# A change to a kernel

A Trainium2 kernel in raw Bass. Each change is traced through the code before it is run; then its result is given, and at the end why.

## The inputs

From the reference program:

~~~python
D_MODEL = 1024
BATCH = 1
SEQ = 256
DEPTH = 2
N_MIXERS = 2
N_NSA_LAYERS = (DEPTH + 1) // 2
N_HG_LAYERS = DEPTH // 2
EPS = 1e-6
ROPE_THETA = 10000.0
NSA_HEADS = 16
NSA_KV_GROUPS = 4
NSA_HPG = NSA_HEADS // NSA_KV_GROUPS
NSA_HEAD_DIM = D_MODEL // NSA_HEADS
NSA_Q_W = NSA_HEADS * NSA_HEAD_DIM
NSA_KV_W = NSA_KV_GROUPS * NSA_HEAD_DIM
NSA_IN = 2 * NSA_Q_W + 6 * NSA_KV_W + 3 * NSA_HEADS
CMP_BLOCK = 32
CMP_STRIDE = 16
CMP_HIDDEN = 4 * NSA_HEAD_DIM
SEL_BLOCK = 64
SEL_TOPK = 16
WINDOW = 512
NSA_QBLOCK = 128
HG_EXPAND = 128
HG_HEADS = D_MODEL // HG_EXPAND
HG_KDIM = HG_EXPAND
HG_VDIM = D_MODEL // HG_HEADS
HG_K_W = HG_HEADS * HG_KDIM
HG_V_W = HG_HEADS * HG_VDIM
HG_IN = 2 * HG_K_W + 2 * HG_V_W
HG_CHUNK = 64
kernel_name = "nsa_hgrn2_interleaved_hybrid"
_drawn_inputs = setup_inputs
def setup_inputs(seed: int = 0) -> dict:
    key = jax.random.key(seed)
    ks = jax.random.split(key, 16)
    nrm = lambda k, shape: jax.random.normal(k, shape, jnp.float32)
    w = lambda k, shape, fan_in: nrm(k, shape) * fan_in ** -0.5
    hd = NSA_HEAD_DIM
    return {
        "x": nrm(ks[0], (BATCH, SEQ, D_MODEL)),
        "norm_w": 1.0 + 0.01 * nrm(ks[1], (DEPTH, D_MODEL)),
        "nsa_w_in": w(ks[2], (N_NSA_LAYERS, D_MODEL, NSA_IN), D_MODEL),
        "nsa_pe_k": 0.02 * nrm(ks[3], (N_NSA_LAYERS, CMP_BLOCK, hd)),
        "nsa_pe_v": 0.02 * nrm(ks[4], (N_NSA_LAYERS, CMP_BLOCK, hd)),
        "nsa_wk1": w(ks[5], (N_NSA_LAYERS, CMP_BLOCK * hd, CMP_HIDDEN), CMP_BLOCK * hd),
        "nsa_wk2": w(ks[6], (N_NSA_LAYERS, CMP_HIDDEN, hd), CMP_HIDDEN),
        "nsa_wv1": w(ks[7], (N_NSA_LAYERS, CMP_BLOCK * hd, CMP_HIDDEN), CMP_BLOCK * hd),
        "nsa_wv2": w(ks[8], (N_NSA_LAYERS, CMP_HIDDEN, hd), CMP_HIDDEN),
        "nsa_w_out": w(ks[9], (N_NSA_LAYERS, NSA_Q_W, D_MODEL), NSA_Q_W),
        "hg_w_in": w(ks[10], (N_HG_LAYERS, D_MODEL, HG_IN), D_MODEL),
        "hg_lb_logits": 0.5 * nrm(ks[11], (DEPTH, HG_K_W)),
        "hg_norm": 1.0 + 0.01 * nrm(ks[12], (N_HG_LAYERS, HG_V_W)),
        "hg_w_out": w(ks[13], (N_HG_LAYERS, HG_V_W, D_MODEL), HG_V_W),
        "final_norm": 1.0 + 0.01 * nrm(ks[14], (D_MODEL,)),
    }
def setup_inputs(seed=0):
    import zlib
    import numpy as np
    out = dict(_drawn_inputs(seed))
    spreads = {}
    factors = {'norm_w': 6.819,
     'nsa_pe_k': 8.0,
     'nsa_pe_v': 32.893,
     'hg_norm': 60.462,
     'final_norm': 33.144}
    for name, (base, spread) in spreads.items():
        noise = np.random.default_rng([zlib.crc32(name.encode()), seed]).standard_normal(out[name].shape)
        drawn = base * np.exp(spread * noise) if base else spread * noise
        out[name] = __import__('jax').numpy.asarray(drawn.astype(out[name].dtype))
    for name, factor in factors.items():
        out[name] = (out[name] * factor).astype(out[name].dtype)
    return out
~~~

## The kernel

This version passes the check below. Parts that the changes do not touch are left out, as marked.

~~~python
from contextlib import ExitStack
import numpy as np
import concourse.bass as bass
from concourse import mybir
P = 128
D = 1024
S = 256
KT = D // P
TT = S // P
UW = 512
H, G, R, HD = 16, 4, 4, 64
CB, CS, NC, NP_ = 32, 16, 15, 32
CH = 256
HH = 8
EPS = 1e-6
NEG = -1e30
NQ = 4
IDLE = (5, 1)
LEVELS = [1, 2, 4, 8, 16, 32, 64]
F32 = mybir.dt.float32
FR = mybir.dt.float32r
BF16 = mybir.dt.bfloat16
U8 = mybir.dt.uint8
ALU = mybir.AluOpType
ACT = mybir.ActivationFunctionType
AX = mybir.AxisListType
NSA_Q, NSA_KC, NSA_KS, NSA_KW, NSA_GL, NSA_Z = 0, 1024, 1536, 2048, 2560, 2608
UNITS = [("nsa", NSA_KS), ("nsa", NSA_KC), ("nsa", NSA_KW), ("nsa", NSA_Q), ("nsa", NSA_Q + UW),
         ("nsa", NSA_Z), ("nsa", NSA_Z + UW), ("nsa_out", 0), ("nsa_out", UW),
         ("hg", 2048), ("hg", 2560), ("hg", 1024), ("hg", 0), ("hg", 1536), ("hg", 512),
         ("hg", 3072), ("hg", 3584), ("hg_out", 0), ("hg_out", UW)]
U_KS, U_KC, U_KW, U_Q0, U_Q1, U_Z0, U_Z1, U_O0, U_O1 = range(9)
V_V0, V_V1, V_F0, V_Q0, V_F1, V_Q1, V_Z0, V_Z1, V_O0, V_O1 = range(9, 19)
NRAW = 2
NS = 4
S_BANKS = (2, 3, 4, 5)
PT_BANKS = (7, 1)
ITEMS = [(0, gp, 2 * gp + g2, rp, None) for gp in range(2) for rp in range(2) for g2 in range(2)]
ITEMS += [(1, gp, 2 * gp + g2, rp, b) for gp in range(2) for rp in range(2) for b in range(2)
          for g2 in range(2)]
NI = len(ITEMS)
NPAIR = NI // 2
JOBS = [(i, gp) for i in range(2) for gp in range(2)]
PAIR_JOB = [JOBS.index(ITEMS[2 * m][:2]) for m in range(NPAIR)]
JOB_LAST = [max(m for m in range(NPAIR) if PAIR_JOB[m] == j) for j in range(4)]
Z_GROUPS = [("pb", u, m2) for u in (U_Z0, U_Z1) for m2 in range(2)]
Z_BANKS = (6, 0, 6, 6)
Z_LAG = 2
Z_ORDER = [(V_Z0, 0), (V_Z1, 0), (V_Z0, 1), (V_Z1, 1)]
STEPS_L = ["diag"] + LEVELS
LAST_LV = len(LEVELS)
RECT_LV = (LAST_LV - 2, LAST_LV - 1)
ORDER = 'HHHAHAHHBAHBABCBCCrDCDgDgDEEEExFGFFKFIgkIgKkIKpJIKLxpkppgqkgqgsqqsszzzztagztzssbzzststzzzszcsvvvvsttzssztzavvtstztvvststsvvbttssoovvvttsocsstsvvvttsstvvtottvvvvtovvooo'
HT_BANKS = ((4, 5, 6, 7), (0, 1, 4, 5))
H_ORDER = 'aaaabbhhbbcccchhddedeeefffFfFFdFFFQFFQQQQQQQGGGGGGGRGRRRRRRRllllzzllllzllllzzzllllzllllzllllzllllzzllzllzozozxxzyyoommmyymnnnsrrsnrsrs'
CMP_BANKS = ((1, 1, 7), (7, 6, 1))
ACT_TURNS = (4, 7, 10, 11, 12, 13, 16, 19, 22)
def schedule():
    out = []
    def add(*step, banks=()):
        out.append((step, tuple(banks)))
    add("idle", 0)
# ... lines 63 to 122 left out
def bank_key(step):
    if step[0] in ("pa", "pb"):
        return step[:3]
    if step[0] == "pv":
        return ("pv", PAIR_JOB[step[1]])
    return step
SCHEDULE = schedule()
# ... lines 130 to 143 left out
USES, LAST = bank_uses()
UNIT_FIRST, UNIT_LAST = {}, {}
# ... lines 146 to 149 left out
def split_places():
    places, before = ({}, {}), 0
    for u in range(2, len(UNITS)):
        free, used = UNIT_LAST[u - 2], UNIT_FIRST[u]
        for q in range(NQ):
            before = n = max(before, min(used - 1, free + SPREAD[u][q]))
            assert n < used
            places[0].setdefault(n, []).append((u, q))
            places[1].setdefault(min(used - 1, n + LAG.get(u, 2)), []).append((u, q))
    return places
HEAD = [part for q in range(4) for t in range(TT)
        for part in (("w", 2 * q + t), ("h", t, 2 * q), ("h", t, 2 * q + 1))]
H_RANK = {part[1:]: n + 1 for n, part in enumerate(part for part in HEAD if part[0] == "h")}
def split_count(u, kk):
    return kk + 1 if u == 0 else KT + NQ * (u - 1) + kk // 2 + 1
SPREAD = {U_KW: (0, 3, 0, 1), U_Q0: (2, 8, 0, 4), U_Q1: (10, 32, 13, 64), U_Z0: (0, 1, 1, 11), U_Z1: (0, 2, 9, 14), U_O0: (11, 21, 6, 40), U_O1: (40, 67, 77, 91), V_V0: (1, 0, 1, 3), V_V1: (0, 0, 9, 18), V_F0: (24, 8, 20, 30), V_Q0: (0, 0, 20, 39), V_F1: (1, 0, 0, 0), V_Q1: (0, 30, 0, 20), V_Z0: (0, 0, 0, 5), V_Z1: (0, 11, 26, 49), V_O0: (0, 0, 4, 0), V_O1: (6, 1, 5, 20)}
GATED_LAG = 7
CMP_LAG = 8
GATED_AT = [max(LAST[("pv", job)], LAST[Z_GROUPS[-1]] + job) for job in range(4)]
LAG = {U_O0: 3, U_O1: 4, V_Z0: 2, U_Z0: 3, U_Q1: 9, V_O1: 1, V_Q0: 8, V_F1: 7, V_Z1: 3, V_F0: 6, V_V1: 3, U_Z1: 4, U_KW: 2, U_Q0: 11, V_V0: 1, V_O0: 3, V_Q1: 4}
SPLIT_HI_AT, SPLIT_LO_AT = split_places()
def program(nc, t_in, out):
    with ExitStack() as ctx:
        def sb(name, shape, dt=F32, scope=ctx):
            return scope.enter_context(nc.sbuf_tensor(name, shape, dt))
        raw = sb("raw", [P, NRAW, KT, UW])
        w_hi = sb("w_hi", [P, 2, KT, UW], FR)
# ... lines 177 to 180 left out
        g_row = sb("g_row", [P, D])
# ... lines 182 to 195 left out
        stat = sb("stat", [P, 3, 5, TT])
# ... lines 197 to 251 left out
        y_hg = sb("y_hg", [P, TT, D], F32, hg)
        attd = y_hg[:, 1].rearrange("p (t h q) -> p t h q", t=TT, h=HH)
        junk = sb("junk", [P, D], BF16, hg)
        hg.close()
        bank = [ctx.enter_context(nc.psum_tensor(f"bank{b}", [P, 512], F32)) for b in range(8)]
        def sem(name):
            return ctx.enter_context(nc.semaphore(name))
# ... lines 259 to 283 left out
        sumsq = sem("sumsq")
        root = sem("root")
        rp_zero = sem("rp_zero")
        x_g = sem("x_g")
# ... lines 288 to 314 left out
        y_lo = sem("y_lo")
        lb_v = sem("lb_v")
        lb_e = sem("lb_e")
        f_lin = sem("f_lin")
        k_lin = sem("k_lin")
        q_f = sem("q_f")
        qk_up = sem("qk_up")
        ft_up = sem("ft_up")
        z_g = sem("z_g")
        o_sq = sem("o_sq")
        o_sum = sem("o_sum")
        o_root = sem("o_root")
        o_rstd = sem("o_rstd")
        o_norm = sem("o_norm")
        done_row = sem("done_row")
        done_right = sem("done_right")
        out_done = sem("out_done")
        def wait_full(eng, key):
            b, k = USES[key]
            eng.wait_ge(filled[b], k + 1)
        def wait_taken(eng, key):
            b, k = USES[key]
            eng.wait_ge(drained[b], k + 1)
        def taken(key):
            return drained[USES[key][0]]
        def bk(key):
            return bank[USES[key][0]]
        def wait_residual(eng, u, t):
            wait_taken(eng, ("pa", u, t))
            wait_taken(eng, ("pa", u + 1, t))
        def wait_unit_used(eng, u):
            wait_full(eng, bank_key(SCHEDULE[UNIT_LAST[u]][0]))
        def wait_pv(eng, it):
            m = it // 2
            if m == JOB_LAST[PAIR_JOB[m]]:
                wait_full(eng, ("pv", PAIR_JOB[m]))
            else:
                eng.wait_ge(pv_done, m + 1 - sum(j < m for j in JOB_LAST))
        def z_rows(group):
            return zT[:, 2 * group:2 * group + 2].rearrange("p k s -> p (k s)")
        def cmp_part(i, part):
            return s_c[:, i].rearrange("p (a e n) -> p a e n", e=2, n=CS)[:, :, part]
        def bc(ap, n, at):
            shape = list(ap.shape)
            return ap.unsqueeze(at).broadcast_to(shape[:at] + [n] + shape[at:])
        def level_totals(s, hh):
            hs = slice(4 * hh, 4 * hh + 4)
            if s == 1:
                return fg[:, hs]
            n = 4 * S // s
            at = HH * (S - 2 * S // s) + n * hh
            return ft[:, at:at + n].rearrange("p (h n) -> p h n", h=4)
        def later(ap, s):
            return ap.rearrange("p (b u s) -> p b u s", u=2, s=s)[:, :, 1]
        def totals(s, hh):
            return level_totals(s, hh).rearrange("p h (b u) -> p h b u", u=2)
        def q_half(u, e):
            h0 = 8 * (u - U_Q0)
            return q2[:, h0:h0 + 8].rearrange("p (h e) s -> p h e s", e=2)[:, :, e]
        def prob_slot(it):
            return (it + 2) % (NS + 1)
        def scale_item(pool, it):
            pool.wait_ge(scale_d, it + 1)
            nb = 4 if ITEMS[it][0] == 0 else 2
            v = lambda ap: ap.rearrange("p (a b) -> p a b", a=nb)
            pb_ = prob[:, prob_slot(it)]
            nc.gpsimd.tensor_tensor(v(pb_), v(pb_), bc(scl[:, it, 0:nb], 512 // nb, 2),
                                    ALU.mult).then_inc(scaled, 1)
        def split_parts(u, q):
            if u not in (U_Z0, U_Z1):
                sl = slice(2 * q, 2 * q + 2)
                return [(w_hi[:, u % 2, sl], raw[:, u % NRAW, sl], w_lo[:, u % 2, sl])]
            tile = lambda w, kk: w[:, u % 2, kk].rearrange("p (r g d) -> p r g d", r=R, d=HD)
            return [(tile(w_hi, kk), raw[:, u % NRAW, kk].rearrange("p (g r d) -> p r g d", r=R, d=HD), tile(w_lo, kk))
                    for kk in (2 * q, 2 * q + 1)]
        CONST_LOADS = [(rope_c[:], t_in["c_rope_c"]), (c_mask[:], t_in["c_mask"]),
# ... lines 391 to 394 left out
        N_CONST = len(CONST_LOADS)
        STAGED = {0: 4, 4: 6, 8: 7}
        STAGE = [(U_KS, 0), (U_KS, 1), (U_KW, 0), (U_KW, 1), (U_Q0, 0), (U_Q0, 1), (U_Q1, 0), (U_Q1, 1)]
        block = ctx.enter_context(nc.Block())
        def load_w1(eng, kv):
            w = t_in["w1" + kv].rearrange("(a j d) h -> a d j h", a=2, d=HD)
            for a in range(2):
                eng.dma_start(w1[a * HD:(a + 1) * HD], w[a]).then_inc(w1_in["kv".index(kv)], 16)
        @block.sync
        def _(sp):
            for u, (kind, col) in enumerate(UNITS):
                if u == 1:
                    sp.dma_start(rope[:], t_in["c_rope"]).then_inc(rope_in, 16)
                if u == NRAW:
                    for dst, src in CONST_LOADS:
                        sp.dma_start(dst, src).then_inc(const_in, 16)
                if u == NRAW + 1:
                    sp.dma_start(wg[:], t_in["nsa"][:, NSA_GL:NSA_Z].rearrange("(k p) n -> p k n", p=P)).then_inc(wg_in, 16)
                    load_w1(sp, "k")
                if u >= NRAW:
                    sp.wait_ge(lo_done, split_count(u - NRAW, KT - 1))
                dst = raw[:, u % NRAW]
                w = t_in[kind][:, col:col + UW]
                if kind == "nsa_out":
                    w = w.rearrange("(gp g2 r d) n -> g2 d gp r n", gp=2, g2=2, r=R)
                    for g2 in range(2):
                        for gp in range(2):
                            sp.dma_start(dst[g2 * HD:(g2 + 1) * HD, gp * R:(gp + 1) * R], w[g2][:, gp]).then_inc(raw_in[u % NRAW], 16)
                    continue
                w = w.rearrange("(k p) n -> p k n", p=P)
                if u == 0:
                    for kk in range(KT):
                        for t, part in {0: ((0, 0),), 1: ((1, 0),), 4: ((0, 1), (1, 1))}.get(kk, ()):
                            half = slice(part * UW, (part + 1) * UW)
                            sp.dma_start(x[:, t, half], t_in["x"][t * P:(t + 1) * P, half]).then_inc(x_in[t][part], 16)
                        sp.dma_start(dst[:, kk], w[:, kk]).then_inc(first_in[kk], 16)
                    continue
                for half in range(2):
                    landed = second_in[half] if u == 1 else raw_in[u % NRAW]
                    sp.dma_start(dst[:, 4 * half:4 * half + 4], w[:, 4 * half:4 * half + 4]).then_inc(landed, 16)
            for t in range(TT):
                sp.wait_ge(done_row, t + 1)
                sp.dma_start(out[t * P:(t + 1) * P, 0:UW], y_hg[:, t, 0:UW]).then_inc(out_done, 16)
            sp.wait_ge(out_done, 32 * TT)
        def raw_count(u):
            return 16 * sum(4 if UNITS[m][0] == "nsa_out" else 2 for m in range(u % NRAW, u + 1, NRAW) if m >= NRAW)
        @block.tensor
        def _(pe):
            def mm(o, lhsT, rhs, start, stop):
                return nc.tensor.matmul(o, lhsT, rhs, start=start, stop=stop, skip_group_check=True)
            def parts(u, kk):
                pe.wait_ge(lo_done, split_count(u, kk))
            def act_ready(L, t, u):
                if u in (U_O0, U_O1):
                    pe.wait_ge(y_lo, 2 * t + 2)
                elif u in (V_O0, V_O1):
                    for q in range(2):
                        wait_taken(pe, ("yT", t, q))
                else:
                    for q in range(2 if L else 4):
                        wait_taken(pe, ("hT", L, t, q))
            for n, (step, banks) in enumerate(SCHEDULE):
# ... lines 457 to 492 left out
                    two = (2 * sl, 2 * sl + 1)
                    hi = [h_hi[:, kk, t * P:(t + 1) * P] for kk in two]
                    for j, kk in enumerate(two):
                        pe.wait_ge(hi_done, split_count(u, kk))
                        pe.wait_ge(h0_hi, H_RANK[t, kk])
                        mm(ps[:], hi[j], w_hi[:, u, kk], kk == 0, False)
                    for j, kk in enumerate(two):
                        parts(u, kk)
                        mm(ps[:], hi[j], w_lo[:, u, kk], False, False)
                        wait_taken(pe, ("hT", 0, t, kk // 2))
                        m = mm(ps[:], h_lo[:, kk, t * P:(t + 1) * P], w_hi[:, u, kk], False, kk == KT - 1)
                elif kind == "pa":
                    _, u, t, sl = step
                    if sl == 0:
                        act_ready(0 if u <= U_O1 else 1, t, u)
                    for kk in (2 * sl, 2 * sl + 1):
                        parts(u, kk)
                        hi = h_hi[:, kk, t * P:(t + 1) * P]
                        mm(ps[:], hi, w_hi[:, u % 2, kk], kk == 0, False)
                        mm(ps[:], hi, w_lo[:, u % 2, kk], False, False)
                        m = mm(ps[:], h_lo[:, kk, t * P:(t + 1) * P], w_hi[:, u % 2, kk], False, kk == KT - 1)
                elif kind == "pb":
                    _, u, m2, sl = step
                    if m2 == 0 and sl == 0:
                        for t in range(TT):
                            act_ready(0 if u <= U_O1 else 1, t, u)
                    j = 2 * m2 + sl // 2
                    for kk in range(4 * (sl % 2), 4 * (sl % 2) + 4):
                        parts(u, kk)
                        o = ps[:, (j % 2) * S:(j % 2 + 1) * S]
                        cols = lambda w: w[:, u % 2, kk, j * P:(j + 1) * P]
                        mm(o, cols(w_hi), h_hi[:, kk], kk == 0, False)
                        mm(o, cols(w_hi), h_lo[:, kk], False, False)
                        m = mm(o, cols(w_lo), h_hi[:, kk], False, kk == KT - 1)
# ... lines 527 to 674 left out
        HI_KEYS = [step for step, _ in SCHEDULE if step[0] == "yT" or step[:2] == ("hT", 1)]
        def squares(act, norm, t):
            unused = sq[:] if norm == 0 else xn_1 if (norm, t) == (1, 0) else junk[:]
            nc.scalar.activation(unused, x[:, t], ACT.Square, accum_out=stat[:, norm, 0, t:t + 1]).then_inc(sumsq, 1)
            act.wait_ge(sumsq, TT * norm + t + 1)
            act.wait_ge(eps_set, 1)
            nc.scalar.activation(stat[:, norm, 1, t:t + 1], stat[:, norm, 0, t:t + 1], ACT.Sqrt,
                                 scale=1.0 / D, bias=eps_t[:]).then_inc(root, 1)
        @block.scalar
        def _(act):
            def split_hi(u, quarters=range(NQ)):
                if u >= 2:
                    wait_unit_used(act, u - 2)
                if u >= NRAW:
                    act.wait_ge(raw_in[u % NRAW], raw_count(u))
                for q in quarters:
                    if u == 1:
                        act.wait_ge(second_in[q // 2], 16)
                    for dst, src, _ in split_parts(u, q):
                        m = nc.scalar.activation(dst, src, ACT.Copy)
                    m.then_inc(hi_done, 1)
            def h0_hi_part(t, kk):
                wait_full(act, ("hT", 0, t, kk // 2))
                ps = bk(("hT", 0, t, kk // 2))
                nc.scalar.activation(h_hi[:, kk, t * P:(t + 1) * P], ps[:, kk % 2 * P:(kk % 2 + 1) * P], ACT.Copy,
                                     scale=g_cols[:, kk:kk + 1]).then_inc(h0_hi, 1)
            def gated_hi(job):
                i, gp = JOBS[job]
                half = (slice(None), slice(4 * gp, 4 * gp + 4), slice(i * P, (i + 1) * P))
                wait_taken(act, ("pv", job))
                wait_full(act, Z_GROUPS[-1])
                nc.scalar.activation(h_hi[half], zT[half], ACT.Copy).then_inc(y_hi, 1)
# ... lines 707 to 711 left out
            for n, (step, _) in enumerate(SCHEDULE):
                kind, key = step[0], bank_key(step)
                if LAST.get(key) == n:
                    ps = bk(key)
                    if step == ("hT", 0, 0, 0):
                        for part in HEAD:
                            if part[0] == "h":
                                h0_hi_part(*part[1:])
                            else:
                                kk = part[1]
                                act.wait_ge(first_in[kk], 16)
                                nc.scalar.activation(w_hi[:, 0, kk], raw[:, 0, kk], ACT.Copy).then_inc(hi_done, 1)
                        split_hi(1)
                        squares(act, 0, 0)
                        act.wait_ge(root, 1)
                        squares(act, 0, 1)
                        nc.scalar.activation(ident_b[:], ident[:], ACT.Copy).then_inc(idents, 1)
                    elif kind == "yT" or (kind == "hT" and step[1] == 1):
                        t, q = (step[2], step[3]) if kind == "hT" else (step[1], step[2])
                        wait_full(act, key)
                        nc.scalar.activation(h_hi[:, 4 * q:4 * q + 4, t * P:(t + 1) * P],
                                             ps[:].rearrange("p (k s) -> p k s", k=4), ACT.Copy).then_inc(taken_hi, 1)
                    elif kind == "stage":
                        j = step[1]
# ... lines 736 to 738 left out
                        if u in (U_KS, U_KW):
                            nc.scalar.activation(k2[:, 0, (U_KS, U_KW).index(u), :, cols],
                                                 ps[:].rearrange("p (k s) -> p k s", k=4), ACT.Copy).then_inc(r_hi, 1)
                        else:
                            for e in range(2):
# ... lines 744 to 746 left out
                    elif kind == "cmp1":
                        if step[1]:
                            wait_full(act, ("cmpT", 0))
                        wait_full(act, key)
                        nc.scalar.activation(hid[:], ps[:, 0:CH], ACT.Copy).then_inc(taken(key), 1)
                        if step[1] == 0:
                            load_w1(act, "v")
# ... lines 754 to 760 left out
                    elif kind == "glT":
                        wait_full(act, key)
                        nc.scalar.activation(gate[:], ps[:, 0:TT * 48].rearrange("p (t c) -> p t c", t=TT), ACT.Copy).then_inc(taken(key), 1)
                    elif kind == "kcT":
                        wait_full(act, key)
                        nc.scalar.activation(kc_t[:], ps[:, 0:P], ACT.Copy).then_inc(taken(key), 1)
                    elif kind == "sc":
                        wait_full(act, key)
                        nc.scalar.activation(s_c[:, step[1]], ps[:], ACT.Copy).then_inc(taken(key), 1)
                        if step[1] == 0:
                            act.wait_ge(lb_v, 1)
# ... lines 772 to 775 left out
                    elif kind == "pcT":
                        wait_full(act, key)
                        nc.scalar.activation(p_ct[:, step[1]], ps[:], ACT.Copy).then_inc(taken(key), 1)
                    elif kind == "pt" and step[1] in ACT_TURNS:
                        it = step[1]
                        wait_pv(act, it - 4)
                        wait_full(act, key)
                        nc.scalar.activation(prob_t[:, it % 4], ps[:], ACT.Copy).then_inc(taken(key), 1)
                    elif kind == "s":
                        it = step[1]
# ... lines 786 to 795 left out
                    elif kind == "pb" and step[1] in (U_Z0, U_Z1):
                        group = Z_GROUPS.index(key)
                        act.wait_ge(z_scaled, group + 1)
                        nc.scalar.activation(ps[:], z_rows(group), ACT.Tanh, scale=0.5).then_inc(z_tanh, 1)
                    elif kind == "pa" and step[1] in (V_V0, V_V1):
                        u, t = step[1], step[2]
                        wait_full(act, key)
                        nc.scalar.activation(v_hg[:, t, (u - V_V0) * UW:(u - V_V0 + 1) * UW], ps[:], ACT.Copy).then_inc(taken(key), 1)
                    elif kind == "pb" and step[1] in (V_F0, V_F1, V_Q0, V_Q1):
                        u, m2 = step[1], step[2]
# ... lines 806 to 810 left out
                    elif kind == "pa" and step[1] in (V_Z0, V_Z1):
                        u, t = step[1], step[2]
                        wait_full(act, key)
                        nc.scalar.activation(z_hg[:, t, (u - V_Z0) * UW:(u - V_Z0 + 1) * UW], ps[:], ACT.Silu).then_inc(taken(key), 1)
                    elif kind == "lev" and step[1] in RECT_LV:
                        _, lv, hh, c = step
# ... lines 817 to 826 left out
                        for e in range(2 * (lv == RECT_LV[-1])):
# ... lines 828 to 831 left out
                            nc.scalar.activation(attn[rows, c, 4 * hh:4 * hh + 4, rows], attd[rows, c, 4 * hh:4 * hh + 4],
                                                 ACT.Copy).then_inc(halves_set, 1)
                    elif kind == "lev" and step[1] == LAST_LV:
                        _, lv, hh, c = step
                        wait_full(act, key)
                        nc.scalar.activation(attn[0:HD, c, 4 * hh:4 * hh + 4, HD:P],
                                             ps[0:HD, 0:4 * HD].rearrange("p (h t) -> p h t", h=4), ACT.Copy).then_inc(taken(key), 1)
                    elif kind == "cross":
                        hh = step[1]
                        wait_full(act, key)
                        nc.scalar.activation(attx[:, 4 * hh:4 * hh + 4], ps[:].rearrange("p (h t) -> p h t", h=4), ACT.Copy).then_inc(taken(key), 1)
                    elif kind == "o":
                        _, c, hh = step
                        o = 2 * c + hh
                        wait_full(act, key)
                        sq = fg[:].rearrange("p h s -> p (h s)")[:, o * 512:(o + 1) * 512]
                        nc.scalar.activation(sq, ps[:], ACT.Square).then_inc(o_sq, 1)
                        if hh == 1:
                            act.wait_ge(o_sum, 2 * c + 2)
                            nc.scalar.activation(ostat[:, c, 1], ostat[:, c, 0], ACT.Sqrt, scale=1.0 / P, bias=eps_t[:]).then_inc(o_root, 1)
                    if key == ("pb", U_KC, 1):
                        act.wait_ge(wg_in, 16)
                        nc.scalar.activation(wg_hi[:], wg[:], ACT.Copy).then_inc(wg_hi_d, 1)
                        act.wait_ge(const_in, 16 * N_CONST)
                        nc.scalar.activation(tri_b[:], tri, ACT.Copy).then_inc(idents, 1)
                    if key == ("pb", V_F0, 0):
                        act.wait_ge(levels_in, 16)
                        for e in range(2):
                            rows = slice(e * HD, (e + 1) * HD)
                            nc.scalar.activation(l_mask[rows], l_land[rows, 0:len(LEVELS) - 1, rows], ACT.Copy).then_inc(masks_cast, 1)
                    if key == ("pa", U_O1, 0):
                        wait_residual(act, U_O0, 0)
                        squares(act, 1, 0)
                        act.wait_ge(y_lo, 4)
                    if key == ("pa", U_O1, 1):
                        act.wait_ge(root, TT + 1)
                        wait_residual(act, U_O0, 1)
                        squares(act, 1, 1)
                    if kind == "pa" and step[1] == V_O0:
                        t = step[2]
                        wait_taken(act, key)
                        st = lambda k: stat[:, 2, k, t:t + 1]
                        nc.scalar.activation(junk[:, 0:UW], x[:, t, 0:UW], ACT.Square, accum_out=st(3)).then_inc(act_step, 1)
                        act.wait_ge(act_step, 2 + 2 * t)
                        nc.scalar.activation(st(4), st(3), ACT.Identity, scale=1.0 / D, bias=eps_t[:]).then_inc(act_step, 1)
                    if kind == "pa" and step[1] == V_O1:
                        t = step[2]
                        wait_taken(act, key)
                        nc.scalar.activation(junk[:, UW:D], x[:, t, UW:D], ACT.Square, accum_out=st(0)).then_inc(sumsq, 1)
                        act.wait_ge(sumsq, 2 * TT + t + 1)
                        act.wait_ge(act_step, 3 + 2 * t)
                        nc.scalar.activation(st(1), st(0), ACT.Sqrt, scale=1.0 / D, bias=st(4)).then_inc(root, 1)
                        right = y_hg[:, t, UW:D]
                        act.wait_ge(rstd, TT * 2 + t + 1)
                        act.wait_ge(x_g, 2 * t + 2)
                        nc.scalar.activation(right, right, ACT.Copy, scale=st(2)).then_inc(done_right, 1)
                        act.wait_ge(done_right, t + 1)
                        act.dma_start(out[t * P:(t + 1) * P, UW:D], right).then_inc(out_done, 16)
                for job in range(4):
                    if n == GATED_AT[job]:
                        gated_hi(job)
                for u, q in SPLIT_HI_AT.get(n, []):
                    split_hi(u, [q])
        @block.vector
        def _(dve):
            steps = [0]
            def step_(ins):
                ins.then_inc(vec_step, 1)
                steps[0] += 1
            def settled():
                dve.wait_ge(vec_step, steps[0])
            V = nc.vector
            def split_lo(u, quarters=range(NQ)):
                for q in quarters:
                    dve.wait_ge(hi_done, split_count(u, 2 * q))
                    for hi, src, lo in split_parts(u, q):
                        m = V.tensor_tensor(lo, src, hi.bitcast(F32), ALU.subtract)
                    m.then_inc(lo_done, 1)
            def gated_lo(job):
                i, gp = JOBS[job]
                half = (slice(None), slice(4 * gp, 4 * gp + 4), slice(i * P, (i + 1) * P))
                dve.wait_ge(y_hi, job + 1)
                V.tensor_tensor(h_lo[half], zT[half], h_hi[half].bitcast(F32), ALU.subtract).then_inc(y_lo, 1)
            def norm(nrm, t, dst, g_n, sig):
                dve.wait_ge(root, TT * nrm + t + 1)
                V.reciprocal(stat[:, nrm, 2, t:t + 1], stat[:, nrm, 1, t:t + 1]).then_inc(rstd, 1)
                dve.wait_ge(rstd, TT * nrm + t + 1)
                dve.wait_ge(g_in[g_n], 16)
                V.scalar_tensor_tensor(dst, x[:, t], stat[:, nrm, 2, t:t + 1], g_row[:], ALU.mult, ALU.mult).then_inc(sig, 1)
            def item_scale(it):
                i, gp, g, rp_, br = ITEMS[it]
# ... lines 923 to 933 left out
            def cmp_probs(i):
# ... lines 935 to 948 left out
                settled()
                V.tensor_tensor(sc, sc, hi, ALU.subtract).then_inc(cmp_scaled, 1)
            V.memset(eps_t[:], EPS).then_inc(eps_set, 1)
            V.memset(rp[:, 0, 0:S], 0.0).then_inc(rp_zero, 1)
            V.memset(ones, 1.0).then_inc(ones_set, 1)
            V.memset(flat[HD:P, :, :, :, NC:CS], 0.0).then_inc(flat_zero, 1)
            dve.wait_ge(ident_in, 16)
            V.tensor_tensor(fold[:], ident[:, 0:HD], ident[:, HD:P], ALU.add).then_inc(fold_set, 1)
            wait_full(dve, ("gc",))
            V.tensor_copy(g_cols[:], bk(("gc",))[:, 0:KT]).then_inc(taken(("gc",)), 1)
            wait_taken(dve, ("gc",))
            def h0_lo_part(t, kk):
                hk = ("hT", 0, t, kk // 2)
                dve.wait_ge(h0_hi, H_RANK[t, kk | 1])
                part = (slice(None), kk, slice(t * P, (t + 1) * P))
                m = V.scalar_tensor_tensor(h_lo[part], bk(hk)[:, kk % 2 * P:(kk % 2 + 1) * P], g_cols[:, kk:kk + 1],
                                           h_hi[part].bitcast(F32), ALU.mult, ALU.subtract)
                if kk % 2:
                    m.then_inc(taken(hk), 1)
            def rstd_diag(t):
                dve.wait_ge(root, t + 1)
                V.reciprocal(stat[:, 0, 2, t:t + 1], stat[:, 0, 1, t:t + 1]).then_inc(rstd, 1)
                dve.wait_ge(rstd, t + 1)
                dve.wait_ge(ident_in, 16)
                V.tensor_scalar(diag[:, t], ident[:], stat[:, 0, 2, t:t + 1], None, ALU.mult).then_inc(diag_set, 1)
            for n, (step, _) in enumerate(SCHEDULE):
                kind, key = step[0], bank_key(step)
                if LAST.get(key) == n:
# ... lines 977 to 998 left out
                    elif kind == "pa" and step[1] in (U_KS, U_KW, U_Q0, U_Q1):
# ... lines 1000 to 1018 left out
                        if is_k:
                            V.scalar_tensor_tensor(b_[:, :, hf:HD], xin[:, :, 0:hf], rs, bc(si[:, hf:HD], nh, 1), ALU.mult,
                                                   ALU.mult).then_inc(r_ab, 1)
                            V.tensor_scalar(v_tok[:, t, (U_KS, U_KW).index(u)].rearrange("p g d -> p (g d)"), ps[:, G * HD:UW],
                                            rs, None, ALU.mult).then_inc(taken(key), 1)
                        else:
                            V.scalar_tensor_tensor(b_[:, :, hf:HD], xin[:, :, 0:hf], rs, bc(si[:, hf:HD], nh, 1), ALU.mult,
                                                   ALU.mult).then_inc(taken(key), 1)
                    elif kind == "stage":
# ... lines 1028 to 1031 left out
                        if u in (U_KS, U_KW):
                            br = (U_KS, U_KW).index(u)
                            V.tensor_tensor(k2[:, 1, br, :, cols], ps[:].rearrange("p (k s) -> p k s", k=4),
                                            k2[:, 0, br, :, cols].bitcast(F32), ALU.subtract).then_inc(taken(key), 1)
                        else:
                            for e in range(2):
# ... lines 1038 to 1094 left out
                    elif kind == "scT":
# ... lines 1096 to 1098 left out
                        V.tensor_tensor(sc, ps[:].rearrange("p (a n) -> p a n", n=NP_)[:, :, 0:CS], bc(c_mask[:, i, 0:CS], H, 1),
                                        ALU.add).then_inc(taken(key), 1)
                        wait_taken(dve, key)
                        step_(V.tensor_reduce(cst[:, i, 0], sc, AX.X, ALU.max, negate=True))
                        settled()
                        V.tensor_tensor(sc, sc, bc(cst[:, i, 0], CS, 2), ALU.add).then_inc(cmp_v, 1)
                    elif kind == "s":
                        it = step[1]
# ... lines 1107 to 1121 left out
                    elif kind == "pv":
                        job = key[1]
                        i, gp = JOBS[job]
                        half = (slice(None), slice(4 * gp, 4 * gp + 4), slice(i * P, (i + 1) * P))
                        wait_full(dve, key)
                        for zk in Z_GROUPS[2 * gp:2 * gp + 2]:
                            wait_taken(dve, zk)
                        V.scalar_tensor_tensor(zT[half], ps[:].rearrange("p (k s) -> p k s", k=4), 0.5, zT[half], ALU.mult,
                                               ALU.mult).then_inc(taken(key), 1)
                        if job == 3:
                            gated_lo(job)
                    elif kind == "pa" and step[1] in (U_O0, U_O1, V_O0, V_O1):
                        u, t = step[1], step[2]
                        c = (u - (U_O0 if u <= U_O1 else V_O0)) * UW
                        wait_full(dve, key)
                        V.tensor_tensor(x[:, t, c:c + UW], x[:, t, c:c + UW], ps[:], ALU.add).then_inc(taken(key), 1)
                        if u in (V_O0, V_O1):
                            wait_taken(dve, key)
                            dve.wait_ge(g_in[3], 16)
                            V.tensor_tensor(y_hg[:, t, c:c + UW], x[:, t, c:c + UW], g_row[:, c:c + UW], ALU.mult).then_inc(x_g, 1)
                        if u == V_O1:
                            dve.wait_ge(root, TT * 2 + t + 1)
                            V.reciprocal(stat[:, 2, 2, t:t + 1], stat[:, 2, 1, t:t + 1]).then_inc(rstd, 1)
                            dve.wait_ge(rstd, TT * 2 + t + 1)
                            dve.wait_ge(x_g, 2 * t + 2)
                            V.tensor_scalar(y_hg[:, t, 0:UW], y_hg[:, t, 0:UW], stat[:, 2, 2, t:t + 1], None, ALU.mult).then_inc(done_row, 1)
                    elif kind == "pb" and step[1] in (V_F0, V_F1) and step[2] == 1:
                        hh = int(step[1] == V_F1)
                        for m2 in range(2):
                            wait_taken(dve, ("pb", step[1], m2))
                        for h in range(4 * hh, 4 * hh + 4):
                            m = V.tensor_scalar(fg[:, h], fg[:, h], lb[:, 5, h:h + 1], lb[:, 4, h:h + 1], ALU.mult, ALU.add)
                        m.then_inc(f_lin, 1)
                        dve.wait_ge(f_lin, hh + 1)
                        V.tensor_scalar(kb[:, 4 * hh:4 * hh + 4], fg[:, 4 * hh:4 * hh + 4], -1.0, 1.0, ALU.mult, ALU.add).then_inc(k_lin, 1)
                        for lv, s in enumerate(LEVELS):
                            if lv:
                                dve.wait_ge(ft_up, 7 * hh + lv)
                            tt = totals(s, hh)
                            V.tensor_tensor(level_totals(2 * s, hh), tt[:, :, :, 0], tt[:, :, :, 1], ALU.mult).then_inc(ft_up, 1)
                    elif kind == "lev":
# ... lines 1163 to 1193 left out
                    elif kind == "o":
                        _, c, hh = step
                        o = 2 * c + hh
                        ys = y_hg[:, c, hh * UW:(hh + 1) * UW]
                        sq = fg[:].rearrange("p h s -> p (h s)")[:, o * 512:(o + 1) * 512]
                        dve.wait_ge(o_sq, o + 1)
                        V.tensor_reduce(ostat[:, c, 0, 4 * hh:4 * hh + 4], sq.rearrange("p (h v) -> p h v", h=4), AX.X, ALU.add).then_inc(o_sum, 1)
                        dve.wait_ge(z_g, Z_ORDER.index((V_Z0 + hh, c)) + 1)
                        V.tensor_tensor(ys, ps[:], z_hg[:, c, hh * UW:(hh + 1) * UW], ALU.mult).then_inc(taken(key), 1)
                        if hh == 1:
                            dve.wait_ge(o_root, c + 1)
                            V.reciprocal(ostat[:, c, 2], ostat[:, c, 1]).then_inc(o_rstd, 1)
                            dve.wait_ge(o_rstd, c + 1)
                            for half in range(2):
                                wait_taken(dve, ("o", c, half))
                                y4 = y_hg[:, c, half * UW:(half + 1) * UW].rearrange("p (h v) -> p h v", h=4)
                                V.tensor_tensor(y4, y4, bc(ostat[:, c, 2, 4 * half:4 * half + 4], P, 2), ALU.mult).then_inc(o_norm, 1)
                    if key == ("pa", V_V1, 1):
                        dve.wait_ge(lb_e, 1)
                        for ins in (lambda: V.tensor_tensor(lb[:, 0], lb[:, 1], lb[:, 2], ALU.add),
                                    lambda: V.reciprocal(lb[:, 3], lb[:, 0]),
                                    lambda: V.tensor_tensor(lb[:, 1:3], lb[:, 1:3], bc(lb[:, 3], 2, 1), ALU.mult),
                                    lambda: V.tensor_tensor(lb[:, 3], lb[:, 1], lb[:, 2], ALU.add),
                                    lambda: V.tensor_tensor(lb[:, 4], lb[:, 3], lb[:, 1], ALU.subtract),
                                    lambda: V.tensor_scalar(lb[:, 5], lb[:, 4], -1.0, 1.0, ALU.mult, ALU.add)):
                            step_(ins())
                            settled()
                    if key == ("pa", U_O1, 0):
                        norm(1, 0, xn_1, 2, normed)
                    if key == ("pa", U_O1, 1):
                        norm(1, 1, y_hg[:, 1], 2, normed)
                for i in range(TT):
                    if n == LAST[("scT", i)] + CMP_LAG:
# ... lines 1227 to 1230 left out
                for group, zk in enumerate(Z_GROUPS):
                    if n == LAST[zk] + Z_LAG:
                        dve.wait_ge(z_tanh, group + 1)
                        V.scalar_tensor_tensor(z_rows(group), bk(zk)[:], 1.0, z_rows(group), ALU.add, ALU.mult).then_inc(taken(zk), 1)
                for u, q in SPLIT_LO_AT.get(n, []):
                    split_lo(u, [q])
        @block.gpsimd
        def _(pool):
            GP = nc.gpsimd
# ... lines 1240 to 1242 left out
            for n, (step, _) in enumerate(SCHEDULE):
                kind, key = step[0], bank_key(step)
                if LAST.get(key) == n:
                    if kind == "pa" and step[1] in (U_KS, U_KW, U_Q0, U_Q1):
# ... lines 1247 to 1257 left out
                        if is_k:
                            twice = lambda ap: bc(ap.rearrange("p (g d) -> p g d", d=HD), 2, 2)
                            GP.tensor_tensor(r.rearrange("p (g u d) -> p g u d", u=2, d=HD), twice(rp[:, 0, 0:w]),
                                             twice(rp[:, 1, 0:w]), ALU.add).then_inc(r_sum, 1)
                        else:
                            GP.tensor_tensor(r, rp[:, 0], rp[:, 1], ALU.add).then_inc(r_sum, 1)
                    elif kind == "pt":
                        it = step[1]
# ... lines 1266 to 1270 left out
                        if it + NS == NI - 1:
                            pool.wait_ge(z_scaled, 4)
                            pool.dma_start(g_row[:], row(t_in["norm_w"][1])).then_inc(g_in[2], 16)
                    elif kind == "pb" and step[1] in (V_F0, V_F1) and step[2] == 1:
                        if step[1] == V_F1:
                            pool.wait_ge(masks_cast, 2)
                            GP.memset(attn[:, :, :, 0:HD], 0.0).then_inc(attn_zero, 1)
                    elif kind == "pa" and step[1] in (V_Z0, V_Z1):
# ... lines 1279 to 1281 left out
                        zs = z_hg[:, t, (u - V_Z0) * UW:(u - V_Z0 + 1) * UW]
                        GP.tensor_tensor(zs, zs, g_row[:, (u - V_Z0) * UW:(u - V_Z0 + 1) * UW], ALU.mult).then_inc(z_g, 1)
                        if u == V_Z1 and t == 1:
                            pool.wait_ge(z_g, 4)
                            pool.dma_start(g_row[:], row(t_in["final_norm"])).then_inc(g_in[3], 16)
                    if key == ("hT", 1, 1, 1):
                        wait_full(pool, key)
                        pool.wait_ge(normed, TT)
                        pool.dma_start(l_land, t_in["c_levels"]).then_inc(levels_in, 16)
                        pool.dma_start(g_row[:], row(t_in["hg_norm"])).then_inc(g_in[1], 16)
def shape_constants():
    f = np.float32
    half = HD // 2
    inv = (f(10000.0) ** (-np.arange(half, dtype=f) / f(half))).astype(f)
    def table(pos, scale):
        ang = pos.astype(f)[:, None] * inv[None, :]
        co, si = np.cos(ang), np.sin(ang)
        return np.concatenate([co, co], 1) * f(scale), np.concatenate([-si, si], 1) * f(scale)
# ... lines 1300 to 1305 left out
    rope_c = np.tile(np.stack(c, 1), (G, 1, 1)).astype(f)
# ... lines 1307 to 1315 left out
def kernel(x, norm_w, nsa_w_in, nsa_pe_k, nsa_pe_v, nsa_wk1, nsa_wk2, nsa_wv1, nsa_wv2, nsa_w_out,
# ... lines 1317 to 1332 left out
    t_in = {k[3:]: nc.dram_tensor(k, v.shape, mybir.dt.from_np(v.dtype), kind="ExternalInput").ap() for k, v in arrays.items()}
    t_in["ident"] = t_in["c_ident"]
    out = nc.dram_tensor("out", (S, D), F32, kind="ExternalOutput").ap()
# ... lines 1336 to 1339 left out
~~~

## The check

Each version is built for the chip and then run in the instruction-level simulator with its race detector on. The run must end, and the outputs must be finite and agree with the reference within bounds. A version can fail by a data race, a semaphore race, a deadlock, NaN or inf, wrong values, a read of memory that it has not written, or a refusal by the build. The simulator fills memory that was never written with NaN and refuses most reads of bytes that still belong to an earlier tile.

## Change 1, to the kernel above

~~~diff
--- before.py
+++ after.py
@@ -16,6 +16,7 @@
 NEG = -1e30
 NQ = 4
 IDLE = (5, 1)
+LEFT = 640
 LEVELS = [1, 2, 4, 8, 16, 32, 64]
 F32 = mybir.dt.float32
 FR = mybir.dt.float32r
@@ -327,6 +328,7 @@
         o_rstd = sem("o_rstd")
         o_norm = sem("o_norm")
         done_row = sem("done_row")
+        res_put = sem("res_put")
         done_right = sem("done_right")
         out_done = sem("out_done")
         def wait_full(eng, key):
@@ -434,7 +436,7 @@
                     sp.dma_start(dst[:, 4 * half:4 * half + 4], w[:, 4 * half:4 * half + 4]).then_inc(landed, 16)
             for t in range(TT):
                 sp.wait_ge(done_row, t + 1)
-                sp.dma_start(out[t * P:(t + 1) * P, 0:UW], y_hg[:, t, 0:UW]).then_inc(out_done, 16)
+                sp.dma_start(out[t * P:(t + 1) * P, 0:LEFT], y_hg[:, t, 0:LEFT]).then_inc(out_done, 16)
             sp.wait_ge(out_done, 32 * TT)
         def raw_count(u):
             return 16 * sum(4 if UNITS[m][0] == "nsa_out" else 2 for m in range(u % NRAW, u + 1, NRAW) if m >= NRAW)
@@ -505,10 +507,13 @@
                     _, u, t, sl = step
                     if sl == 0:
                         act_ready(0 if u <= U_O1 else 1, t, u)
+                    onto = key == ("pa", V_O1, 1)
+                    if onto and sl == 0:
+                        pe.wait_ge(res_put, 1)
                     for kk in (2 * sl, 2 * sl + 1):
                         parts(u, kk)
                         hi = h_hi[:, kk, t * P:(t + 1) * P]
-                        mm(ps[:], hi, w_hi[:, u % 2, kk], kk == 0, False)
+                        mm(ps[:], hi, w_hi[:, u % 2, kk], kk == 0 and not onto, False)
                         mm(ps[:], hi, w_lo[:, u % 2, kk], False, False)
                         m = mm(ps[:], h_lo[:, kk, t * P:(t + 1) * P], w_hi[:, u % 2, kk], False, kk == KT - 1)
                 elif kind == "pb":
@@ -876,17 +881,20 @@
                         nc.scalar.activation(st(4), st(3), ACT.Identity, scale=1.0 / D, bias=eps_t[:]).then_inc(act_step, 1)
                     if kind == "pa" and step[1] == V_O1:
                         t = step[2]
-                        wait_taken(act, key)
-                        nc.scalar.activation(junk[:, UW:D], x[:, t, UW:D], ACT.Square, accum_out=st(0)).then_inc(sumsq, 1)
+                        if t == 0:
+                            wait_taken(act, key)
+                        else:
+                            wait_full(act, key)
+                        nc.scalar.activation(junk[:, UW:D], ps[:] if t else x[:, t, UW:D], ACT.Square, accum_out=st(0)).then_inc(sumsq, 1)
                         act.wait_ge(sumsq, 2 * TT + t + 1)
                         act.wait_ge(act_step, 3 + 2 * t)
                         nc.scalar.activation(st(1), st(0), ACT.Sqrt, scale=1.0 / D, bias=st(4)).then_inc(root, 1)
-                        right = y_hg[:, t, UW:D]
+                        right = y_hg[:, t, LEFT:D]
                         act.wait_ge(rstd, TT * 2 + t + 1)
                         act.wait_ge(x_g, 2 * t + 2)
                         nc.scalar.activation(right, right, ACT.Copy, scale=st(2)).then_inc(done_right, 1)
                         act.wait_ge(done_right, t + 1)
-                        act.dma_start(out[t * P:(t + 1) * P, UW:D], right).then_inc(out_done, 16)
+                        act.dma_start(out[t * P:(t + 1) * P, LEFT:D], right).then_inc(out_done, 16)
                 for job in range(4):
                     if n == GATED_AT[job]:
                         gated_hi(job)
@@ -1134,17 +1142,21 @@
                         u, t = step[1], step[2]
                         c = (u - (U_O0 if u <= U_O1 else V_O0)) * UW
                         wait_full(dve, key)
-                        V.tensor_tensor(x[:, t, c:c + UW], x[:, t, c:c + UW], ps[:], ALU.add).then_inc(taken(key), 1)
+                        whole = key == ("pa", V_O1, 1)
+                        if not whole:
+                            V.tensor_tensor(x[:, t, c:c + UW], x[:, t, c:c + UW], ps[:], ALU.add).then_inc(taken(key), 1)
                         if u in (V_O0, V_O1):
-                            wait_taken(dve, key)
+                            if not whole:
+                                wait_taken(dve, key)
                             dve.wait_ge(g_in[3], 16)
-                            V.tensor_tensor(y_hg[:, t, c:c + UW], x[:, t, c:c + UW], g_row[:, c:c + UW], ALU.mult).then_inc(x_g, 1)
+                            V.tensor_tensor(y_hg[:, t, c:c + UW], ps[:] if whole else x[:, t, c:c + UW], g_row[:, c:c + UW],
+                                            ALU.mult).then_inc(x_g, 1)
                         if u == V_O1:
                             dve.wait_ge(root, TT * 2 + t + 1)
                             V.reciprocal(stat[:, 2, 2, t:t + 1], stat[:, 2, 1, t:t + 1]).then_inc(rstd, 1)
                             dve.wait_ge(rstd, TT * 2 + t + 1)
                             dve.wait_ge(x_g, 2 * t + 2)
-                            V.tensor_scalar(y_hg[:, t, 0:UW], y_hg[:, t, 0:UW], stat[:, 2, 2, t:t + 1], None, ALU.mult).then_inc(done_row, 1)
+                            V.tensor_scalar(y_hg[:, t, 0:LEFT], y_hg[:, t, 0:LEFT], stat[:, 2, 2, t:t + 1], None, ALU.mult).then_inc(done_row, 1)
                     elif kind == "pb" and step[1] in (V_F0, V_F1) and step[2] == 1:
                         hh = int(step[1] == V_F1)
                         for m2 in range(2):
@@ -1208,6 +1220,9 @@
                                 wait_taken(dve, ("o", c, half))
                                 y4 = y_hg[:, c, half * UW:(half + 1) * UW].rearrange("p (h v) -> p h v", h=4)
                                 V.tensor_tensor(y4, y4, bc(ostat[:, c, 2, 4 * half:4 * half + 4], P, 2), ALU.mult).then_inc(o_norm, 1)
+                    if key == ("yT", 1, 1):
+                        wait_taken(dve, ("o", 1, 1))
+                        V.tensor_copy(bk(("pa", V_O1, 1))[:], x[:, 1, UW:D]).then_inc(res_put, 1)
                     if key == ("pa", V_V1, 1):
                         dve.wait_ge(lb_e, 1)
                         for ins in (lambda: V.tensor_tensor(lb[:, 0], lb[:, 1], lb[:, 2], ALU.add),
~~~

### Trace

1. Hunks in the diff's order.
 - `LEFT = 640`: a column split point.
 - `res_put`: a new semaphore.
 - Sync output DMA: columns 0:640 of `y_hg[:, t]` in place of 0:512.
 - Tensor "pa": for `("pa", V_O1, 1)` a wait on `res_put`, and the `kk == 0` start flag is dropped.
 - Scalar V_O1: for t = 1, `wait_full` replaces `wait_taken` and Square reads `ps[:]` (the PSUM bank) in place of `x`; the right part becomes 640:1024.
 - Vector "pa": for `("pa", V_O1, 1)` the residual add, its `taken` increment and its wait go, and the multiply by `g_row` reads `ps[:]`; the scale covers 0:640.
 - Vector after `("yT", 1, 1)`: a copy of `x[:, 1, UW:D]` into that bank, incrementing `res_put`.

2. Does the 640 split leave a column unwritten or written twice? For t = 0 and 1, DVE scales `y_hg[:, t, 0:LEFT]` in place and ACT scales `y_hg[:, t, LEFT:D]`, which are 640 and 384 columns, disjoint. DVE's scale now reads columns 512:640, which its own V_O1 multiply wrote; `dve.wait_ge(x_g, 2 * t + 2)` precedes it. At t = 1 the value is 4, which is all four multiplies. ACT waits for the same count. The sync DMA reads 0:640 after `done_row` t+1, and ACT's DMA reads 640:1024 after `done_right` t+1. `out_done` gets 4 × 16 = 64 = 32 × TT. The split holds.

3. Is the residual's source final when it is copied? `x[:, 1, UW:D]` is last changed by the add for `("pa", U_O1, 1)`; the printed V_O1 add for t = 1 is now skipped. `norm(1, 1, ...)` comes after that add, and `("yT", 1, 1)` lies far later. The same DVE stream carries semaphore waits, such as `wait_residual` feeding `root` and then `norm`, so the add completed long before. The copy reads settled data.

4. Is the copy legal, and is the bank free? It is a VectorE write of fp32 into PSUM, 512 columns, one bank, which is allowed. `wait_taken(dve, ("o", 1, 1))` covers DVE's own earlier read, and ACT's Square of an "o" bank precedes that through `o_sq`. The bank number and previous user of `("pa", V_O1, 1)` come from `schedule` and `bank_uses`, which are left out; the new wait suggests `("o", 1, 1)`, but this is not printed. PE waits for `res_put` at 1 before `sl == 0`, so the copy is complete before the first matmul. The ordering of copy and matmuls closes.

5. Will the first matmul add to the copied residual? With `kk == 0 and not onto` false, all 24 matmuls of this group have start False. The Trainium skill's PSUM page says a VectorE write does not set the written bits: such a matmul adds where an earlier matmul left the bit set and overwrites where it is clear. It also says that a start clears bits over the whole 2 KiB bank on the written quadrants. So the residual survives in all 512 columns only if the previous user left all 512 bits set. If that user is an "o" step with four heads of 128 columns, a start on every head would leave bits only in the last 128 columns, and the residual would be lost in 384. A start on the first head alone would leave all set. The "o" matmuls lie in lines 527 to 674, left out. This is a serious but undecided risk of wrong values.

6. Does the missing `taken` increment starve a wait? For the removed drain at t = 1, the printed waiter was ACT's `wait_taken(act, key)`, which is now `wait_full` for t = 1. At t = 0 the increment and wait both remain. DVE's own wait is guarded by `if not whole`. `V_O1` at t = 1 is the last output group, and no printed line waits for its drain. No deadlock shows here; a later user of the bank would be in `schedule`, left out.

7. Are the sums right at t = 1, given the residual is in the bank? ACT's `st(0)` accumulates squares of `ps` over 512 columns, and `st(4)` carries the first half from V_O0: `sumsq` 2·2+1+1 = 6 and `act_step` 3+2 = 5 are as before. The multiply takes one PSUM input and one SBUF input, which is legal on VectorE. The arithmetic matches the old form.

8. What orders the two readers of that bank? Scalar, t = 1: `wait_full(act, key)` then `activation(junk[:, UW:D], ps[:] ..., ACT.Square ...)`. Vector, t = 1: `wait_full(dve, key)`, `dve.wait_ge(g_in[3], 16)`, then `tensor_tensor(y_hg..., ps[:], g_row...)`. Both are released by the same `filled` count. `g_in[3]` is a DMA of `final_norm` issued after the four `z_g` products, and orders nothing against ACT's Square.

9. Could some other semaphore order them? Square increments `sumsq`, on which only ACT waits; then Sqrt increments `root`, which DVE awaits only after its multiply. DVE's multiply increments `x_g`, which ACT awaits only after its Square. So neither read precedes the other. Both cover 128 partitions and 512 columns, which is every quadrant of one bank.

10. Do two reads matter? The Trainium skill's PSUM page says ScalarE reading together with VectorE reading one bank and quadrant raises `PSUM_COLLISION`, with wrong data for the readers. The version before had no such pair here: ACT read `x` after DVE's drain. Elsewhere the printed code orders such reads: "o" has DVE wait for `o_sq`, and `h0_lo_part` waits for `H_RANK[t, kk | 1]`, so that for an even kk DVE holds until ACT has also read the other half of that bank. That wait is more than the data alone needs, and agrees with a rule per bank. Step 8's question therefore ends in an unordered access by two engines to one bank.

11. Weighing. The split, counts, copy ordering and arithmetic hold. Two hazards remain: the unordered ACT and DVE reads of the `("pa", V_O1, 1)` bank, which the printed lines show on every schedule, and the inherited written bits, which hang on unprinted lines. The first is met while the program runs, before outputs are compared. The forecast is a PSUM bank conflict, with lost residual as the next likeliest fault; a pass needs a detector that lets two reads share a bank, and bits set in all columns.

Verdict before the run: it fails with a data race (chance of passing: 36 in 100).

### Result

The version failed with a data race.

~~~text
PsumBankConflict: PSUM bank conflict (core 0): Activation READ(bank3) and the earlier DVE READ(bank3) both use PSUM bank 3, partitions 0-31, and nothing orders them: the earlier instruction is DVE instruction #418 and engine Activation is only synchronized with DVE instructions through #416.
Prior Instruction I-4532 : DVE TensorTensor wait:S[g_in3]>=16 out=[dt.float32@y_hg_set+1536:[[2048, 128], [1, 512]]] in=[dt.float32@bank3_set:[[512, 128], [1, 512]], dt.float32@g_row_set+512:[[1024, 128], [1, 512]]] op=AluOpType.mult  update:S[x_g]++1
Current Instruction I-3655 : ACT Activation wait:S[filled3]>=15 out=[dt.bfloat16@junk_set+512:[[1024, 128], [1, 512]], dt.float32@stat_set+21:[[30, 128], [1, 1]]] in=[dt.float32@bank3_set:[[512, 128], [1, 512]], 0, 1, 0] func=ActivationFunctionType.Square  update:S[sumsq]++1
~~~

## Trying a fix

Steps 8 to 10 already found this fault: bank 3 is the bank of `("pa", V_O1, 1)`, DVE instruction #418 is the multiply by `g_row`, and ACT's `Square`, released by `filled3>=15`, knows DVE only through #416. DVE must wait for `sumsq`, as "o" does with `o_sq`.

~~~diff
--- before.py
+++ after.py
@@ -1149,4 +1149,6 @@
                             if not whole:
                                 wait_taken(dve, key)
+                            else:
+                                dve.wait_ge(sumsq, 2 * TT + t + 1)
                             dve.wait_ge(g_in[3], 16)
                             V.tensor_tensor(y_hg[:, t, c:c + UW], ps[:] if whole else x[:, t, c:c + UW], g_row[:, c:c + UW],
~~~

The count is 6: two squares for each of three norms, all on ACT, so the sixth is the Square that reads the bank. That Square waits only for `filled`, so no cycle arises, and the multiply then follows it. At t = 0 nothing changes. What remains is step 5's risk: if the bank's last user left written bits clear, the residual is overwritten and values are wrong. That rests on unprinted lines and holds the chance down. Chance of passing: 70 in 100.

The patched version passed the check.

The run confirms that the wait on `sumsq` cures the fault, and that in the simulator the residual survived; the patched version was not run on a chip. It gives up only the overlap of the two reads, and the printed code shows no other place to mend. One count is loose: "two squares for each of three norms" is false for the last norm, which has four. Two of those signal `act_step`, so `sumsq` still reaches 6.

## Why change 1 failed

The rule is on the Trainium skill's PSUM page: two engines may not use one bank and quadrant together, read with read included. There readers mostly get wrong data, so a chip would be harmed when the reads overlap, which the shared release makes likely (not run). In the earlier kernel ACT read `x` after `wait_taken` at this step, so it did not read the bank of this group.

The trace in hindsight. Steps 8 to 10 decided it. One detail is false in step 3: "The same DVE stream carries semaphore waits, such as `wait_residual`"; that call is `wait_residual(act, ...)`, an ACT wait, and DVE waits on `root` in `norm`. The step's conclusion stands. The counts hold: 24 matmuls, `sumsq` 6, `act_step` 5, `out_done` 64.

Steps 4 and 5 rested on left-out lines for the bank's previous user and its start flags. The doubt about written bits is answered for the simulator: the patched version changes neither the unstarted group nor the copy, its DVE still takes the sum with the residual from `ps[:]` alone, and its values agree. On a chip this is not run.

To carry over. When a change makes a second engine use the same quadrant of a PSUM bank, find the semaphore that puts one engine's access after the other's, even if both only read; two waits on the same `filled` count order nothing between them.
